# A change to a kernel

A Trainium2 kernel in Tile. Each change is traced through the code before it is run; then its result is given, and at the end why.

## The inputs

From the reference program:

~~~python
D_MODEL = 1024
BATCH = 1
SEQ = 1024
DEPTH = 2
GRID_W = 64
CTX_LEN = 256
N_MIXERS = 2
HEAD_DIM = 64
NORM_EPS = 1e-6
ATTN_SCALE = HEAD_DIM ** -0.5
A_HEADS = 16
A_KV_HEADS = 4
A_GROUP = A_HEADS // A_KV_HEADS
A_WIDTH = A_HEADS * HEAD_DIM
A_KV_WIDTH = A_KV_HEADS * HEAD_DIM
A_IN = 2 * A_WIDTH + 2 * A_KV_WIDTH
ROPE_THETA = 10000.0
ROPE_AXIS_DIM = HEAD_DIM // 2
ROPE_HALF = ROPE_AXIS_DIM // 2
Q_BLOCK = 128
B_HEADS = 16
B_WIDTH = B_HEADS * HEAD_DIM
B_IN = 4 * B_WIDTH
WIN_R = 8
WIN_C = 16
N_A_LAYERS = (DEPTH + N_MIXERS - 1) // N_MIXERS
N_B_LAYERS = DEPTH // N_MIXERS
kernel_name = "hybrid_gqa_natten_prefix_dit"
_drawn_inputs = setup_inputs
def setup_inputs(seed: int = 0) -> dict:
    key = jax.random.key(seed)
    ks = jax.random.split(key, 20)
    f32 = jnp.float32
    d = D_MODEL
    nrm = lambda k, shp, s: (jax.random.normal(k, shp, f32) * s)
    return {
        "x": nrm(ks[0], (BATCH, SEQ, d), 1.0),
        "c": nrm(ks[1], (BATCH, d), 1.0),
        "ctx": nrm(ks[2], (BATCH, CTX_LEN, d), 1.0),
        "c_ctx": nrm(ks[3], (d,), 1.0),
        "norm_g": 1.0 + nrm(ks[4], (DEPTH, d), 0.02),
        "w_mod": nrm(ks[5], (DEPTH, d, 3 * d), 0.5 * d ** -0.5),
        "b_mod": nrm(ks[6], (DEPTH, 3 * d), 0.01),
        "a_w_in": nrm(ks[7], (N_A_LAYERS, d, A_IN), d ** -0.5),
        "a_q_norm_g": 1.0 + nrm(ks[8], (N_A_LAYERS, HEAD_DIM), 0.02),
        "a_k_norm_g": 1.0 + nrm(ks[9], (N_A_LAYERS, HEAD_DIM), 0.02),
        "a_w_out": nrm(ks[10], (N_A_LAYERS, A_WIDTH, d), A_WIDTH ** -0.5),
        "b_w_in": nrm(ks[11], (N_B_LAYERS, d, B_IN), d ** -0.5),
        "b_rpb": nrm(ks[12], (N_B_LAYERS, B_HEADS, 2 * WIN_R - 1, 2 * WIN_C - 1), 0.02),
        "b_w_out": nrm(ks[13], (N_B_LAYERS, B_WIDTH, d), B_WIDTH ** -0.5),
        "final_norm_g": 1.0 + nrm(ks[14], (d,), 0.02),
    }
def setup_inputs(seed=0):
    import zlib
    import numpy as np
    out = dict(_drawn_inputs(seed))
    spreads = {}
    factors = {'ctx': 3.171,
     'norm_g': 8.0,
     'b_mod': 8.0,
     'a_q_norm_g': 8.0,
     'a_k_norm_g': 8.0,
     'b_rpb': 59.029,
     'final_norm_g': 8.337}
    for name, (base, spread) in spreads.items():
        noise = np.random.default_rng([zlib.crc32(name.encode()), seed]).standard_normal(out[name].shape)
        drawn = base * np.exp(spread * noise) if base else spread * noise
        out[name] = __import__('jax').numpy.asarray(drawn.astype(out[name].dtype))
    for name, factor in factors.items():
        out[name] = (out[name] * factor).astype(out[name].dtype)
    return out
~~~

## The kernel

This version passes the check below. Parts that the changes do not touch are left out, as marked.

~~~python
from contextlib import ExitStack
import numpy as np
import concourse.bass as bass
import concourse.tile as tile
from concourse import mybir
from concourse.masks import make_identity
from concourse._compat import with_exitstack
F32 = mybir.dt.float32
F16 = mybir.dt.float16
BF16 = mybir.dt.bfloat16
AF = mybir.ActivationFunctionType
ALU = mybir.AluOpType
AX = mybir.AxisListType
PSUM = bass.MemoryType.PSUM
DRAM = bass.MemoryType.DRAM
P = 128
D = 1024
KT = D // P
NX = 8
NC = 2
NT = NX + NC
TOK = NT * P
HD = 64
NH = 16
NKV = 4
EPS = 1e-6
WS = 32.0
CSH = 3.0
NEG = -1.0e30
GW, GR = 64, 16
def timeline(items):
    live = [[g, float(a), (float(b) - a) / tot, 0.0] for g, a, b, tot in items]
    while live:
        it = min(live, key=lambda e: e[1] + e[2] * e[3])
        try:
            c = next(it[0])
            it[3] += c
            yield c
        except StopIteration:
            live.remove(it)
def once(f):
    f()
    yield 1.0
def run_all(g):
    for _ in g:
        pass
@with_exitstack
def trunk_kernel(ctx, tc, x, cx, cc, norm_g, b_cols, sel_c, w_mod, b_mod, a_w_in, a_qg, a_kg, a_w_out,
                 b_w_in, rpb, rpbf, b_w_out, fin_g, cos_t, sin_t, mask_q, mask_k, out):
    nc = tc.nc
    V, S, G, T, DM = nc.vector, nc.scalar, nc.gpsimd, nc.tensor, nc.sync
    main = ctx.enter_context(tc.tile_pool(name="main", bufs=1))
    com = ctx.enter_context(tc.tile_pool(name="com", bufs=2))
    dram = ctx.enter_context(tc.tile_pool(name="dram", bufs=1, space=DRAM))
    psum = ctx.enter_context(tc.tile_pool(name="psum", bufs=2, space=PSUM))
    def ps_pj(name, dt=F32, shape=(P, 512)):
        return psum.tile(list(shape), dt, name=name, tag="pj", bufs=2)
    def ps_mx(name, dt=F32, shape=(P, 512)):
        return psum.tile(list(shape), dt, name=name, tag="mx", bufs=2)
    def ps_st(name):
        return psum.tile([P, 512], F32, name=name, tag="st", bufs=2)
    def ps_pv(name):
        return psum.tile([P, 2, 129], F32, name=name, tag="pv", bufs=2)
    start_order = ExitStack()
    start_order.enter_context(tc.manual_schedule(engines={mybir.EngineType.SP}))
    idf = main.tile([P, P], F32, name="idf")
    make_identity(nc, idf)
    id16 = main.tile([P, P], F16, name="id16")
    V.tensor_copy(id16, idf)
    mhalf = main.tile([P, 8], F32, name="mhalf")
    V.memset(mhalf, -0.5)
    cct = main.tile([P, 2 * KT], F32, name="cct")
    DM.dma_start(cct, cc)
    cth = main.tile([P, 2 * KT], F32, name="cth")
    S.activation(cth, cct, AF.Tanh, scale=0.5)
    s2 = main.tile([P, KT, 32], F32, name="s2")
    G.memset(s2, 0.0)
    V.scalar_tensor_tensor(s2[:, :, 0:2], cth.rearrange("p (a b) -> p a b", b=2), 1.0,
                           cct.rearrange("p (a b) -> p a b", b=2), op0=ALU.add, op1=ALU.mult)
    sel = main.tile([P, 2], F32, name="sel")
    DM.dma_start(sel, sel_c)
    ng = main.tile([P, 2, KT], F32, name="ng")
    DM.dma_start(ng, norm_g)
    bsc = main.tile([P, 2, 2, KT], F32, name="bsc")
    DM.dma_start(bsc, b_cols)
    gb = main.tile([P, 2, KT], F32, name="gb")
    V.scalar_tensor_tensor(gb.rearrange("p a b -> p (a b)"), bsc[:, 1].rearrange("p a b -> p (a b)"), 1.0,
                           ng.rearrange("p a b -> p (a b)"), op0=ALU.add, op1=ALU.mult)
    hg = main.tile([P, 2, KT], F32, name="hg")
    V.tensor_scalar_mul(hg, ng, 0.5)
    acol = [main.tile([P, KT, 2], F32, name=f"acol{l}") for l in range(2)]
    scol = [main.tile([P, KT, 2], F32, name=f"scol{l}") for l in range(2)]
    gate_d = dram.tile([2, 2, D], F32, name="gate_d")
    def mod_cols(l, kt, pool=None):
        if pool is not None:
            tiles = []
            for j in range(2):
                wm = pool.tile([P, 4, 2, P], F32, name=f"wm{l}{kt}{j}", tag="wm", bufs=7)
# ... lines 99 to 102 left out
        else:
            tiles = []
            for j in range(KT // 2):
                st = com.tile([P, 2, 2, P], F32, name=f"wm{l}{kt}{j}", tag="stage", bufs=4)
# ... lines 107 to 113 left out
        row = ap.tile([P, 2, P], F32, name=f"mrow{l}{kt}", tag="mrow", bufs=1)
# ... lines 115 to 118 left out
        V.tensor_scalar(acol[l][:, kt, :], pc[:, 1, :], hg[:, l, kt:kt + 1], gb[:, l, kt:kt + 1], op0=ALU.mult,
                        op1=ALU.add)
        V.tensor_scalar(scol[l][:, kt, :], pc[:, 0, :], 0.5, bsc[:, 0, l, kt:kt + 1], op0=ALU.mult, op1=ALU.add)
    def mod_gates(l):
        ps = ps_mx(f"pmg{l}")
        for step in range(KT // 2):
            for j in range(4):
                kt, n = 2 * step + j // 2, j % 2
                st = com.tile([P, 512], F32, name=f"wg{l}{step}{j}", tag="stage", bufs=4)
                DM.dma_start(st, w_mod[l, kt * P:(kt + 1) * P, 2 * D + n * 512:2 * D + n * 512 + 512])
                T.matmul(ps[32 * j:32 * j + 2, :], s2[:, kt, 0:2], st, start=step == 0, stop=step == KT // 2 - 1)
            yield 910
        for j in range(2):
            row = ap.tile([2, 512], F32, name=f"row{l}{j}", tag="row", bufs=2)
            DM.dma_start(row, b_mod[l:l + 1, 2 * D + j * 512:2 * D + j * 512 + 512].broadcast_to([2, 512]))
            for i in range(2):
                V.scalar_tensor_tensor(row, ps[64 * i + 32 * j:64 * i + 32 * j + 2, :], 0.5, row, op0=ALU.mult,
                                       op1=ALU.add)
            V.tensor_scalar_mul(row, row, 1.0 / WS)
            DM.dma_start(gate_d[l, :, j * 512:j * 512 + 512], row)
        yield 100
    def rstd_from(pool, ss, n, mul, add, tag):
        ms = pool.tile([P, 8], F32, name="ms_" + tag, tag="ms" + tag, bufs=2)
        V.tensor_scalar(ms[:, 0:n], ss, mul, add, op0=ALU.mult, op1=ALU.add)
        rs = pool.tile([P, 8], F32, name="rs_" + tag, tag="rs" + tag, bufs=2)
        G.tensor_tensor(rs[:, 0:n], ms[:, 0:n], mhalf[:, 0:n], op=ALU.pow)
        return rs
    def ln_tile(pool, xt, l, s, hi, lo, c0, nm):
        jk = pool.tile([P, D], BF16, name="xj" + nm, tag="xj", bufs=1)
        ss = pool.tile([P, 1], F32, name="lss" + nm, tag="lss", bufs=2)
        S.activation(jk, xt, AF.Square, accum_out=ss)
        rs = rstd_from(pool, ss, 1, 1.0 / D, EPS, "ln")
        V.tensor_scalar_mul(xt, xt, rs[:, 0:1])
        for hf in range(2):
# ... lines 153 to 156 left out
            tf = pool.tile([P, 4, P], F32, name=f"tf{nm}{hf}", tag="tf", bufs=2)
# ... lines 158 to 165 left out
    def load_w(wt, src_ap, kt0, nk, width, nm):
        st = com.tile([P, 512], F32, name="ws" + nm, tag="stage", bufs=4)
        ins = src_ap(st)
        h = wt[:, 0, kt0:kt0 + nk, :].rearrange("p a b -> p (a b)")
        o = wt[:, 1, kt0:kt0 + nk, :].rearrange("p a b -> p (a b)")
        S.activation(h, st, AF.Copy, scale=WS)
        V.scalar_tensor_tensor(o, st, WS, h, op0=ALU.mult, op1=ALU.subtract)
        return ins
    def proj24(ps_out, lhs, rhs):
        n = 0
        for kt in range(KT):
            for a, b in ((0, 0), (0, 1), (1, 0)):
                T.matmul(ps_out, lhs(a, kt), rhs(b, kt), start=n == 0, stop=n == 3 * KT - 1)
                n += 1
    x_hi = main.tile([P, KT, NX * P], F16, name="x_hi", tag="X0")
    x_lo = main.tile([P, KT, NX * P], F16, name="x_lo", tag="X1")
    xstage = [main.tile([P, 4, D], F32, name=f"xstage{j}", tag=f"Y{j}") for j in range(2)]
    tc.swap_default_side()
    ypool = ExitStack()
    yp = ypool.enter_context(tc.tile_pool(name="yp", bufs=1))
    oc_hi = yp.tile([P, KT, NC * P], F16, name="oc_hi")
    oc_lo = yp.tile([P, KT, NC * P], F16, name="oc_lo")
    tc.swap_default_side()
    apool = ExitStack()
    ap = apool.enter_context(tc.tile_pool(name="apool", bufs=1))
    xc_hi = ap.tile([P, KT, NC * P], F16, name="xc_hi")
    xc_lo = ap.tile([P, KT, NC * P], F16, name="xc_lo")
    k1 = ap.tile([P, NKV, TOK], F16, name="k1")
    k2 = ap.tile([P, NKV, TOK], F16, name="k2")
    v1 = ap.tile([P, NT, NKV, 129], F16, name="v1")
    G.memset(k2[64:65], 1.0)
    G.memset(v1[:, :, :, 64:65], 2.0 * WS * WS)
    gcq = ap.tile([P, NX, HD], F32, name="gcq")
    gsq = ap.tile([P, NX, HD], F32, name="gsq")
    gcol = ap.tile([P, HD], F32, name="gq")
    gks = ap.tile([P, HD], F32, name="gk")
    def hA(part, kt, t):
        if t < NX:
            return (x_hi, x_lo)[part][:, kt, t * P:(t + 1) * P]
        return (xc_hi, xc_lo)[part][:, kt, (t - NX) * P:(t - NX + 1) * P]
    def norm_rope_split(pool, psv, nt, nh, t0, gc, gs, gplain, nm):
        n = nt * nh
        qn = pool.tile([P, 4, HD], F32, name="qn" + nm, tag="qb", bufs=2)
        S.copy(qn, psv)
        sq = pool.tile([P, 4, HD], F32, name="sq" + nm, tag="qa", bufs=2)
        G.tensor_tensor(sq, qn, qn, op=ALU.mult)
        ss = pool.tile([P, 4], F32, name="qss" + nm, tag="qss", bufs=2)
        V.tensor_reduce(ss, sq, axis=AX.X, op=ALU.add)
        rs = rstd_from(pool, ss, n, 1.0 / HD, EPS * WS * WS, "q")
        V.tensor_tensor(qn, qn, rs[:, 0:n].unsqueeze(2).broadcast_to([P, n, HD]), op=ALU.mult)
        t1 = pool.tile([P, 4, HD], F32, name="t1" + nm, tag="qa", bufs=2)
        q16 = pool.tile([P, 4, 2, HD], F16, name="q16" + nm, tag="q16", bufs=2)
        if t0 < NX:
            t2 = pool.tile([P, 4, HD], F32, name="t2" + nm, tag="qc", bufs=2)
# ... lines 220 to 234 left out
    lp = lpool.enter_context(tc.tile_pool(name="lpool", bufs=1))
    gck = lp.tile([P, NX, HD], F32, name="gck")
    gsk = lp.tile([P, NX, HD], F32, name="gsk")
    wkv = lp.tile([P, 2, KT, 512], F16, name="wkv")
    def a_src(kt0, nk, ncol):
        starts = ncol
        wd = 512 // (nk * len(starts))
        step = starts[1] - starts[0] if len(starts) > 1 else wd
        def f(st):
            for j in range(nk):
                a = a_w_in[(kt0 + j) * P:(kt0 + j + 1) * P, starts[0]:starts[0] + 1]
                src = bass.AP(a.tensor, a.offset, [[2560, P], [step, len(starts)], [1, wd]])
                ins = DM.dma_start(st[:, j * (512 // nk):(j + 1) * (512 // nk)].rearrange("p (r c) -> p r c", c=wd),
                                   src)
            return ins
        return f
    ct = lp.tile([P, NX, HD], F32, name="ct")
    sn = lp.tile([P, NX, HD], F32, name="sn")
    def load_tables():
        DM.dma_start(ct, cos_t)
        DM.dma_start(sn, sin_t)
        DM.dma_start(gcol, a_qg[0:1, :].broadcast_to([P, HD]))
        DM.dma_start(gks, a_kg[0:1, :].broadcast_to([P, HD]))
        V.tensor_scalar_mul(gcol, gcol, HD ** -0.5)
        for g, c_, s_ in ((gks, gck, gsk), (gcol, gcq, gsq)):
            gv = g.unsqueeze(1).broadcast_to([P, NX, HD])
            G.tensor_tensor(c_, ct, gv, op=ALU.mult)
            G.tensor_tensor(s_, sn, gv, op=ALU.mult)
    xts = {}
    def ln_pre(t):
        xt = xstage[t // 4][:, t % 4] if t < NX else lp.tile([P, D], F32, name=f"xt{t}", tag="xt", bufs=2)
        DM.dma_start(xt, x[t * P:(t + 1) * P, :] if t < NX else cx[(t - NX) * P:(t - NX + 1) * P, :])
        jk = lp.tile([P, D], BF16, name=f"xj{t}", tag="xj", bufs=1)
        ss = lp.tile([P, 1], F32, name=f"xss{t}", tag="lss", bufs=2)
        S.activation(jk, xt, AF.Square, accum_out=ss)
        rs = rstd_from(lp, ss, 1, 1.0 / D, EPS, "ln")
        V.tensor_scalar_mul(xt, xt, rs[:, 0:1])
        xts[t] = xt
    def h_kt(t0, n, kt):
        s, hi, lo, c0 = (0, x_hi, x_lo, t0 * P) if t0 < NX else (1, xc_hi, xc_lo, 0)
        ps = ps_pj(f"pl{t0}{kt}", shape=(P, n, P))
        for j in range(n):
            T.transpose(ps[:, j, :], xts[t0 + j][:, kt * P:(kt + 1) * P], idf)
        tf = lp.tile([P, 4, P], F32, name=f"tf{t0}{kt}", tag="tf", bufs=2)
        S.activation(tf[:, 0:n], ps, AF.Identity, scale=acol[0][:, kt, s:s + 1], bias=scol[0][:, kt, s:s + 1])
        c = slice(c0, c0 + n * P)
        tv = tf[:, 0:n].rearrange("p a b -> p (a b)")
        V.tensor_copy(hi[:, kt, c], tv)
        V.tensor_tensor(lo[:, kt, c], tv, hi[:, kt, c], op=ALU.subtract)
    def kv_mm(ps, t, kt):
        for n, (a, b) in enumerate(((0, 0), (0, 1), (1, 0))):
            T.matmul(ps, hA(a, kt, t), wkv[:, b, kt, :], start=kt == 0 and n == 0, stop=kt == KT - 1 and n == 2)
# ... lines 287 to 299 left out
    def ps_kv(t):
        tag = "st" if t % 4 < 2 else "pv"
        return psum.tile([P, 512], F32, name=f"pkv{t}", tag=tag, bufs=2)
# ... lines 303 to 306 left out
    for kt in range(KT):
# ... lines 308 to 320 left out
    for kt in range(KT):
# ... lines 322 to 326 left out
        for kt in range(KT):
# ... lines 328 to 333 left out
    o_hi = main.tile([P, KT, NX * P], F16, name="oa_hi", tag="Y0")
    o_lo = main.tile([P, KT, NX * P], F16, name="oa_lo", tag="Y1")
    apool2 = ExitStack()
    aq = apool2.enter_context(tc.tile_pool(name="aq", bufs=2))
    apool3 = ExitStack()
    aj = apool3.enter_context(tc.tile_pool(name="aj", bufs=2))
    NPAIR = NH // 2
# ... lines 341 to 344 left out
    def a_load(u):
        wa[u] = aj.tile([P, 2, KT, 256], F16, name=f"wa{u}", tag="wa", bufs=2)
        for j in range(KT // 2):
            ins = load_w(wa[u], a_src(2 * j, 2, [u * P, 1536 + u * P]), 2 * j, 2, 256, f"a{u}{j}")
            if u == 3:
                hold["dma"] = ins.ins
            yield 1.0
    def a_proj(u, at):
        q16s = {}
        def mm(b):
            wt = wa[u]
            pt_ = b // 2
            if b % 2 == 0:
                n = PTN[pt_]
                pairs[(u, pt_)] = tuple(
                    aq.tile([P, 2, n * P], F16, name=f"{w}{u}{pt_}", tag=f"{w}{pt_}", bufs=2) for w in ("q1", "q2")
                ) + (aq.tile([P, n, P], F32, name=f"sz{u}{pt_}", tag=f"sz{pt_}", bufs=2),
                     [aq.tile([P, 4, 3], F32, name=f"mxp{u}{pt_}{i}", tag=f"mxp{i}", bufs=3) for i in range(2)])
            sz = pairs[(u, pt_)][2]
            ps = ps_pj(f"pa{u}{b}", shape=(P, 2, 2, P))
            for i in range(2):
# ... lines 366 to 375 left out
            th = aj.tile([P, 2 * P], F32, name=f"th{u}{b}", tag="th", bufs=2)
            zf = ps[:, 1].rearrange("p t f -> p (t f)")
            S.activation(th, zf, AF.Tanh, scale=0.5 / WS)
            o = 2 * (b % 2)
            V.scalar_tensor_tensor(sz[:, o:o + 2].rearrange("p t f -> p (t f)"), th, 1.0, zf, op0=ALU.add,
                                   op1=ALU.mult)
        def post(b):
            q1, q2 = pairs[(u, b // 2)][0:2]
            pt = ps_mx(f"pqt{u}{b}", dt=F16, shape=(P, 4, P))
            for j in range(4):
                T.transpose(pt[:, j, :], q16s[b][:, j].rearrange("p a d -> p (a d)"), id16)
            c = slice((b % 2) * 256, (b % 2) * 256 + 256)
            S.copy(q1[:, :, c].rearrange("p h (t q) -> p h t q", q=P), pt.rearrange("p (t h) q -> p h t q", h=2))
            V.tensor_copy(q2[0:64, :, c], q1[0:64, :, c])
            yield 220
        def mgen(b):
            q1, _, _, mxs = pairs[(u, b // 2)]
            g = u // 2
            for i in range(2):
                if b < NX // 2:
                    for t in (2 * (b % 2), 2 * (b % 2) + 1):
                        for ch in range(2):
                            pm = ps_mx(f"pm{u}{b}{i}{t}{ch}")
                            T.matmul(pm, q1[0:64, i, t * P:(t + 1) * P], k1[0:64, g, ch * 512:(ch + 1) * 512],
                                     start=True, stop=True)
                            V.tensor_reduce(mxs[i][:, t, ch:ch + 1], pm, axis=AX.X, op=ALU.max)
                            yield 220
                pm = ps_mx(f"pmc{u}{b}{i}", shape=(P, 2, 256))
                t0 = 2 * (b % 2)
                for j in range(2):
                    T.matmul(pm[:, j, :], q1[0:64, i, (t0 + j) * P:(t0 + j + 1) * P], k1[0:64, g, NX * P:TOK],
                             start=True, stop=True)
                V.tensor_reduce(mxs[i][:, t0:t0 + 2, 2], pm, axis=AX.X, op=ALU.max)
                yield 220
        def rows(pt_):
            q2, mxs = pairs[(u, pt_)][1], pairs[(u, pt_)][3]
            n = PTN[pt_]
            for i in range(2):
                if pt_ < 2:
                    mx = aq.tile([P, 4], F32, name=f"mx{u}{pt_}{i}", tag="mxa", bufs=2)
# ... lines 416 to 418 left out
                nm16 = aq.tile([P, 4], F16, name=f"nm{u}{pt_}{i}", tag="nm", bufs=2)
                V.tensor_scalar(nm16[:, 0:n], mx[:, 0:n], -1.0, CSH, op0=ALU.mult, op1=ALU.add)
                put_rows(nm16, q2, i, n, f"{u}{pt_}{i}")
                yield 200
        items = []
        for b in range(NT // 2):
            v = at + 0.2 * b
            items.append((mm(b), v, v + 0.2, 5120))
            items.append((post(b), v + 0.29, v + 0.30, 220))
            m = 2200 if b < 4 else 440
            items.append((mgen(b), v + 0.31, v + 0.31 + 0.2 * m / 2200, m))
            if b in (1, 3, 4):
                v += 0.52 if b < 4 else 0.36
                items.append((rows(b // 2), v, v + 0.02, 400))
        return items
    def put_rows(nm16, q2, i, ntile, nm):
        for c0 in range(0, ntile, 4):
            n = min(4, ntile - c0)
            pr = ps_mx(f"pr{nm}{c0}")
            for j in range(n):
                T.matmul(pr[64:65, j * P:(j + 1) * P], nm16[:, c0 + j:c0 + j + 1], id16, start=True, stop=True)
            S.copy(q2[64:65, i, c0 * P:(c0 + n) * P], pr[64:65, 0:n * P])
    def o_evict(pool, pv, og, ot, sz, t0, i, nm):
        oc = pool.tile([P, 2, HD], F32, name="oc" + nm, tag="oc", bufs=2)
        S.copy(oc, pv[:, :, 65:129])
        rs = pool.tile([P, 2], F32, name="ors" + nm, tag="ors", bufs=2)
        V.reciprocal(rs, pv[:, :, 64])
        V.tensor_tensor(oc, pv[:, :, 0:HD], oc, op=ALU.add)
        for t in range(2):
            V.scalar_tensor_tensor(og[:, ot + t, i * HD:(i + 1) * HD], oc[:, t], rs[:, t:t + 1],
                                   sz[:, t0 + t, i * HD:(i + 1) * HD], op0=ALU.mult, op1=ALU.mult)
    nsplit = [0]
    def p_split(hi, lo, p32, every=7):
        nsplit[0] += 1
        eng = V if nsplit[0] % every == 0 else G
        eng.tensor_tensor(lo, p32, hi, op=ALU.subtract)
    def pv_mm(pvs, hi, lo, rhs_hl, rhs_h, n, first, last):
        for t in range(n):
            o = pvs[t // 2]
            T.matmul(o[:, t % 2, :], hi[:, t * P:(t + 1) * P], rhs_hl, start=first and t % 2 == 0, stop=False)
            T.matmul(o[:, t % 2, 0:65], lo[:, t * P:(t + 1) * P], rhs_h, start=False, stop=last and t % 2 == 1)
    def o_out(og, n, hi, lo, u, c0, nm):
        po = psum.tile([P, 4, P], F32, name="po" + nm, tag="pv", bufs=2)
        for t in range(n):
            T.transpose(po[:, t, :], og[:, t, :], idf)
        c = slice(c0, c0 + n * P)
        pf = po[:, 0:n].rearrange("p t q -> p (t q)")
        S.copy(hi[:, u, c], pf)
        V.tensor_tensor(lo[:, u, c], pf, hi[:, u, c], op=ALU.subtract)
    og_t = {}
    def a_att(u, pt_):
        q1, q2, sz, _ = pairs[(u, pt_)]
        g = u // 2
        n = PTN[pt_]
        pend = []
        def flush(lag):
            while len(pend) > lag:
                pend.pop(0)()
        def p_tiles(st, nm):
            ph = aq.tile([P, 512], F16, name="ph" + nm, tag="ph", bufs=5)
            S.activation(ph, st, AF.Exp)
            p32 = aq.tile([P, 512], F32, name="pf" + nm, tag="pf", bufs=3)
            S.activation(p32, st, AF.Exp)
            pl = aq.tile([P, 512], F16, name="pl" + nm, tag="pl", bufs=5)
            p_split(ph, pl, p32, 7 if u < 7 else 2)
            return ph, pl
        og = aq.tile([P, 4, P], F32, name=f"og{u}{pt_}", tag="og", bufs=2)
        for i in range(2):
            pvs = [ps_pv(f"pv{u}{i}{pt_}{j}") for j in range(n // 2)]
            if pt_ < 2:
                for kt in range(NT):
                    st = ps_st(f"st{u}{i}{pt_}{kt}")
                    kc = slice(kt * P, (kt + 1) * P)
                    T.matmul(st, k1[:, g, kc], q1[:, i, :], start=True, stop=False)
                    T.matmul(st, k2[0:65, g, kc], q2[0:65, i, :], start=False, stop=True)
                    ph, pl = p_tiles(st, f"{u}{i}{pt_}{kt}")
                    pend.append(lambda pvs=pvs, ph=ph, pl=pl, kt=kt: pv_mm(
                        pvs, ph, pl, v1[:, kt, g, :], v1[:, kt, g, 0:65], 4, kt == 0, kt == NT - 1))
                    flush(3)
                    yield 800
            else:
                st = ps_st(f"stc{u}{i}")
                for j in range(2):
                    kc = slice((NX + j) * P, (NX + j + 1) * P)
                    o = st[:, j * 256:(j + 1) * 256]
                    T.matmul(o, k1[:, g, kc], q1[:, i, :], start=True, stop=False)
                    T.matmul(o, k2[0:65, g, kc], q2[0:65, i, :], start=False, stop=True)
                ph, pl = p_tiles(st, f"c{u}{i}")
                def cpv(pvs=pvs, ph=ph, pl=pl):
                    for j in range(2):
                        c = slice(j * 256, (j + 1) * 256)
                        pv_mm(pvs, ph[:, c], pl[:, c], v1[:, NX + j, g, :], v1[:, NX + j, g, 0:65], 2, j == 0, j == 1)
                pend.append(cpv)
                yield 800
            def fin(pvs=pvs, i=i):
                for j, pv in enumerate(pvs):
                    o_evict(aq, pv, og, 2 * j, sz, 2 * j, i, f"{u}{i}{pt_}{j}")
                if i == 1:
                    if pt_ < 2:
                        o_out(og, 4, o_hi, o_lo, u, pt_ * 512, f"{u}{pt_}")
                    else:
                        o_out(og, 2, oc_hi, oc_lo, u, 0, f"{u}c")
            pend.append(fin)
        flush(0)
        yield 800
    wout = {}
    def load_wout(src, nm):
        ws = []
        wout[nm] = ws
        for hf in range(2):
            w = main.tile([P, 2, KT, 512], F16, name=f"wo{nm}{hf}", tag=f"X{hf}")
            ws.append(w)
            for kt in range(KT):
                def f(st, kt=kt, hf=hf):
                    DM.dma_start(st, src[kt * P:(kt + 1) * P, hf * 512:(hf + 1) * 512])
                load_w(w, f, kt, 1, 512, f"o{nm}{kt}{hf}")
                yield 100
    run_all(a_load(0))
    PSH = 0.47
    AT = [u - (0.75, 0.75, 0.75, 0.75, 0.82, 0.95, 1.1, 1.3)[u] for u in range(NPAIR)]
    items = []
    for u in range(NPAIR):
        if u < NPAIR - 2:
            w = ((0, u, u + PSH, 16800), (1, u + PSH, u + 2 * PSH, 16800), (2, u + 2 * PSH, u + 1, 2400))
        else:
            v = 0.5 * (u - NPAIR + 2)
            w = ((0, 6 + v, 6.5 + v, 16800), (1, 7 + v, 7.47 + v, 16800), (2, 7.47 + v, 7.5 + v, 2400))
        for pt_, v0, v1_, c in w:
            items.append((a_att(u, pt_), v0, v1_, c))
        items += a_proj(u, AT[u])
        if u:
            items.append((a_load(u), AT[u - 1] + 0.05, AT[u - 1] + 0.5, 4))
    items.append((mod_gates(0), 0.1, 0.4, 3740))
    items.append((mod_gates(1), 1.1, 1.4, 3740))
    for kt in range(KT):
        v = 2.1 + 0.5 * kt + (0.0 if kt % 2 == 0 else -0.1)
        items.append((once(lambda kt=kt: mod_cols(1, kt)), v, v + 0.01, 1))
    opool = ExitStack()
    x1_d = dram.tile([NX * P, D], F32, name="x1_d")
    gts, x1s, ops = {}, {}, {}
    def open_out():
        apool3.close()
        tc.swap_default_side()
        ops["op"] = opool.enter_context(tc.tile_pool(name="opool", bufs=1))
        tc.swap_default_side()
    def a_out(t, halves=(0, 1), tag="st"):
        op = ops["op"]
        s = 0 if t < NX else 1
        if s not in gts:
            gts[s] = op.tile([P, D], F32, name=f"gt{s}", tag="gt", bufs=1)
            DM.dma_start(gts[s], gate_d[0, s:s + 1, :].broadcast_to([P, D]))
        if t not in x1s:
            xt = op.tile([P, D], F32, name=f"xr{t}", tag="xt", bufs=1 if t < 4 else 1)
            DM.dma_start(xt, x[t * P:(t + 1) * P, :] if t < NX else cx[(t - NX) * P:(t - NX + 1) * P, :])
            x1s[t] = (op.tile([P, D], F32, name=f"x1{t}", tag="x1", bufs=4), xt)
        x1, xt = x1s[t]
        oh, ol = (o_hi, o_lo) if t < NX else (oc_hi, oc_lo)
        c = slice(t * P, (t + 1) * P) if t < NX else slice((t - NX) * P, (t - NX + 1) * P)
        for hf in halves:
            ps = psum.tile([P, 512], F32, name=f"poa{t}{hf}", tag=tag, bufs=2)
            hc = slice(hf * 512, (hf + 1) * 512)
            w = wout["a"][hf]
            n = 0
            for kt in range(KT):
                for a, b in ((0, 0), (0, 1), (1, 0)):
                    T.matmul(ps, (oh, ol)[a][:, kt, c], w[:, b, kt, :], start=n == 0, stop=n == 3 * KT - 1)
                    n += 1
                yield 640
            V.tensor_tensor(x1[:, hc], ps, gts[s][:, hc], op=ALU.mult)
            G.tensor_tensor(x1[:, hc], x1[:, hc], xt[:, hc], op=ALU.add)
        if t < NX and halves[-1] == 1:
            DM.dma_start(x1_d[t * P:(t + 1) * P, :], x1)
    items.append((load_wout(a_w_out, "a"), 6.85, 7.0, 1600))
    items.append((once(open_out), 7.01, 7.02, 1))
    for t in range(4):
        items.append((a_out(t, tag="pj"), 7.1 + 0.25 * t, 7.35 + 0.25 * t, 10240))
    run_all(timeline(items))
    apool2.close()
    apool.close()
    bpool = ctx.enter_context(tc.tile_pool(name="bpool", bufs=1))
    hb_hi = bpool.tile([P, KT, TOK], F16, name="hb_hi")
    hb_lo = bpool.tile([P, KT, TOK], F16, name="hb_lo")
    tc.swap_default_side()
    lnpool = ExitStack()
    lnp = lnpool.enter_context(tc.tile_pool(name="lnpool", bufs=1))
    tc.swap_default_side()
    def b_ln(t):
        yield from ln_tile(lnp, x1s[t][0], 1, 0 if t < NX else 1, hb_hi, hb_lo, t * P, f"b{t}")
    for step in ("l0", "l1", "o4", "l2", "l3", "o5", "l4", "o6", "l5", "o7", "l6", "o80", "o90", "l7", "o81", "l8",
                 "o91", "l9"):
        t = int(step[1])
        if step[0] == "l":
            run_all(b_ln(t))
        elif len(step) == 2:
            run_all(a_out(t))
        else:
            run_all(a_out(t, (int(step[2]),), "st" if t == 8 else "pv"))
    lnpool.close()
    opool.close()
    ypool.close()
    bl = ctx.enter_context(tc.tile_pool(name="bl", bufs=1))
    tc.swap_default_side()
    bq = ctx.enter_context(tc.tile_pool(name="bq", bufs=2))
    mq = bl.tile([P, 5, P], BF16, name="mq")
    mk = bl.tile([P, 5, P], BF16, name="mk")
    DM.dma_start(mq, mask_q)
    DM.dma_start(mk, mask_k)
    ob_hi = main.tile([P, KT, NX * P], F16, name="ob_hi", tag="Y0")
    ob_lo = main.tile([P, KT, NX * P], F16, name="ob_lo", tag="Y1")
    toe = []
    for nm, src in (("q", rpb), ("k", rpbf)):
        td = dram.tile([GR, NH, 31, GR], F32, name="toe" + nm)
        with tc.issue_after(hold["dma"]):
            for r in range(GR):
                a = bass.AP(src.tensor, src.offset + 15 - r, [[31 * 31, NH], [31, 31], [1, GR]])
                DM.dma_start(td[r], a)
        toe.append(td)
    bpairs = {}
    tabs = {}
    hb = (hb_hi, hb_lo)
    def b_table(h, w):
        td, mk_, nm = ((toe[0], mq, "q"), (toe[1], mk, "k"))[w]
        tb = bl.tile([P, 5, P], F32, name=f"tb{nm}{h}", tag="tb" + nm, bufs=2)
        tabs[(h, w)] = tb
        flat = tb[:, 1:4].rearrange("p a b -> p (a b)")
        for c in range(8):
            DM.dma_start(flat[c * GR:(c + 1) * GR, :],
                         td[:, h].rearrange("r e k -> r (e k)")[:, (7 - c) * GR:(7 - c) * GR + 384])
        G.tensor_tensor(tb[:, 0], tb[:, 1], mk_[:, 0], op=ALU.add)
        G.tensor_tensor(tb[:, 4], tb[:, 3], mk_[:, 4], op=ALU.add)
        G.tensor_tensor(tb[:, 1:4], tb[:, 1:4], mk_[:, 1:4], op=ALU.add)
    wb = {}
    def b_load(u):
        wb[u] = main.tile([P, 2, KT, 512], F16, name=f"wb{u}", tag=f"X{u % 2}")
        for kt in range(KT):
            def src(st, kt=kt):
                a = b_w_in[kt * P:(kt + 1) * P, u * P:u * P + 1]
                DM.dma_start(st.rearrange("p (r c) -> p r c", c=P),
                             bass.AP(a.tensor, a.offset, [[4 * D, P], [D, 4], [1, P]]))
            load_w(wb[u], src, kt, 1, 512, f"b{u}{kt}")
            yield 1.0
    def b_qk(u):
        wt = wb[u]
        q1 = bq.tile([P, 2, NX * P], F16, name=f"bq1{u}", tag="q1")
        q2 = bq.tile([P, 2, NX * P], F16, name=f"bq2{u}", tag="q2")
        k1_ = bq.tile([P, 2, TOK], F16, name=f"bk1{u}", tag="k1")
        k2_ = bq.tile([P, 2, TOK], F16, name=f"bk2{u}", tag="k2")
        v1_ = bq.tile([P, NT, 2, 129], F16, name=f"bv1{u}", tag="v1")
        sz = bq.tile([P, NX, P], F32, name=f"bsz{u}", tag="sz")
        bpairs[u] = (q1, q2, k1_, k2_, v1_, sz)
        G.memset(k2_[64:65], 1.0)
        G.memset(v1_[:, :, :, 64:65], 2.0 * WS * WS)
        for which in range(2):
            for c0, n in ((0, 512), (512, 512)) + (((1024, 256),) if which else ()):
# ... lines 673 to 681 left out
                for i in range(2):
                    src = ps[i * 64:(i + 1) * 64, 0:n]
                    cs = slice(c0, c0 + n)
                    if which == 0:
                        sc = HD ** -0.5 / WS
# ... lines 687 to 695 left out
    def b_vz(u):
        wt = wb[u]
        v1_, sz = bpairs[u][4:6]
        for b in range(NT // 2):
            ps = ps_pj(f"pvz{u}{b}", shape=(P, 2, 2, P))
# ... lines 701 to 714 left out
            for j in range(2):
                vv = ps[:, 0, j].rearrange("p (h d) -> p h d", d=HD)
                S.copy(v1_[:, 2 * b + j, :, 0:HD], vv)
                V.tensor_tensor(v1_[:, 2 * b + j, :, 65:129], vv, v1_[:, 2 * b + j, :, 0:HD], op=ALU.subtract)
            if b < NX // 2:
                th = bq.tile([P, 2 * P], F32, name=f"bth{u}{b}", tag="th", bufs=1)
                zf = ps[:, 1].rearrange("p t f -> p (t f)")
                S.activation(th, zf, AF.Tanh, scale=0.5 / WS)
                V.scalar_tensor_tensor(sz[:, 2 * b:2 * b + 2].rearrange("p t f -> p (t f)"), th, 1.0, zf,
                                       op0=ALU.add, op1=ALU.mult)
    def b_max(u, i):
        q1, q2, k1_, k2_, v1_, sz = bpairs[u]
        tq = tabs[(2 * u + i, 0)]
        mn = bl.tile([P, NX], F32, name=f"bmn{u}{i}", tag="bmn", bufs=2)
        mc = bl.tile([P, NX], F32, name=f"bmc{u}{i}", tag="bmc", bufs=2)
        for t in range(NX):
# ... lines 731 to 736 left out
            jk = bl.tile([P, 3, P], BF16, name=f"jk{u}{i}{t}", tag="jk", bufs=1)
            V.tensor_tensor_reduce(jk[:, 0:n], pm[:, 0:n], tsel, op0=ALU.add, op1=ALU.max, scale=1.0,
                                   scalar=-3.0e38, accum_out=mn[:, t:t + 1])
            yield 170
# ... lines 741 to 747 left out
        V.tensor_tensor(mn, mn, mc, op=ALU.max)
        nm16 = bl.tile([P, NX], F16, name=f"bnm{u}{i}", tag="bnm", bufs=2)
        V.tensor_scalar(nm16, mn, -1.0, CSH, op0=ALU.mult, op1=ALU.add)
        put_rows(nm16, q2, i, NX, f"b{u}{i}")
        yield 300
    def b_att(u, i):
        q1, q2, k1_, k2_, v1_, sz = bpairs[u]
        tk = tabs[(2 * u + i, 1)]
        pend = []
        def flush(lag):
            while len(pend) > lag:
                pend.pop(0)()
        def s_block(kt, qc, n, nm):
            st = ps_st(nm)
            kc = slice(kt * P, (kt + 1) * P)
            T.matmul(st[:, 0:n], k1_[:, i, kc], q1[:, i, qc], start=True, stop=False)
            T.matmul(st[:, 0:n], k2_[0:65, i, kc], q2[0:65, i, qc], start=False, stop=True)
            return st
        pn = {}
        for hf in range(2):
            pvs = [ps_pv(f"bpv{u}{i}{hf}{j}") for j in range(2)]
            if i == 0:
                og_t[hf] = bl.tile([P, 4, P], F32, name=f"bog{u}{hf}", tag=f"og{hf}", bufs=1)
            og = og_t[hf]
            for j in range(2):
                st = s_block(NX + j, slice(hf * 512, (hf + 1) * 512), 512, f"bsc{u}{i}{hf}{j}")
                nm = f"{u}{i}{hf}{j}"
                ch = bl.tile([P, 512], F16, name="bch" + nm, tag="ch", bufs=2)
                S.activation(ch, st, AF.Exp)
                cf = bl.tile([P, 512], F32, name="bcf" + nm, tag="cf", bufs=2)
                S.activation(cf, st, AF.Exp)
                cl = bl.tile([P, 512], F16, name="bcl" + nm, tag="cl", bufs=2)
                p_split(ch, cl, cf)
                pend.append(lambda pvs=pvs, ch=ch, cl=cl, j=j: pv_mm(
                    pvs, ch, cl, v1_[:, NX + j, i, :], v1_[:, NX + j, i, 0:65], 4, j == 0, False))
                flush(2)
                yield 850
            for kt in (range(0, 5) if hf == 0 else range(5, 8)):
                lo_, hi_ = max(0, kt - 1), min(NX, kt + 2)
                m = hi_ - lo_
                n = m * P
                st = s_block(kt, slice(lo_ * P, hi_ * P), n, f"bsn{u}{i}{kt}")
                nm = f"{u}{i}{kt}"
                pb = bl.tile([P, 3, P], F32, name="bpn" + nm, tag="pn", bufs=2)
                sv = st[:, 0:n].rearrange("p (a b) -> p a b", b=P)
                if kt == 0:
                    V.tensor_tensor(pb[:, 0:2], sv, tk[:, 2:4], op=ALU.add)
                elif kt == 1:
                    V.tensor_tensor(pb[:, 0:3:2], sv[:, 0:3:2], tk[:, 0:4:3], op=ALU.add)
                    V.tensor_tensor(pb[:, 1], sv[:, 1], tk[:, 2], op=ALU.add)
                elif kt == 6:
                    V.tensor_tensor(pb[:, 0:3:2], sv[:, 0:3:2], tk[:, 1:5:3], op=ALU.add)
                    V.tensor_tensor(pb[:, 1], sv[:, 1], tk[:, 2], op=ALU.add)
                elif kt == 7:
                    V.tensor_tensor(pb[:, 0:2], sv, tk[:, 1:3], op=ALU.add)
                else:
                    V.tensor_tensor(pb, sv, tk[:, 1:4], op=ALU.add)
                ph = bl.tile([P, 3, P], F16, name="bph" + nm, tag="pnh", bufs=5)
                S.activation(ph[:, 0:m], pb[:, 0:m], AF.Exp)
                S.activation(pb[:, 0:m], pb[:, 0:m], AF.Exp)
                pl = bl.tile([P, 3, P], F16, name="bpl" + nm, tag="pnl", bufs=5)
                p_split(ph[:, 0:m], pl[:, 0:m], pb[:, 0:m])
                pn[kt] = (ph, pl, lo_)
                yield 320
            def fin(pvs=pvs, og=og, hf=hf):
                for j in range(2):
                    t0 = hf * 4 + 2 * j
                    todo = [(kt, t) for kt in range(NX) for t in range(2) if abs(kt - (t0 + t)) <= 1]
                    for x_, (kt, t) in enumerate(todo):
                        ph, pl, l_ = pn[kt]
                        b_ = t0 + t - l_
                        T.matmul(pvs[j][:, t, :], ph[:, b_, :], v1_[:, kt, i, :], start=False, stop=False)
                        T.matmul(pvs[j][:, t, 0:65], pl[:, b_, :], v1_[:, kt, i, 0:65], start=False,
                                 stop=x_ == len(todo) - 1)
                    o_evict(bl, pvs[j], og, 2 * j, sz, t0, i, f"b{u}{i}{hf}{j}")
                if i == 1:
                    o_out(og, 4, ob_hi, ob_lo, u, hf * 512, f"b{u}{hf}")
            pend.append(fin)
        flush(0)
        yield 2000
    C_QK, C_VZ, C_BM = 40 * 640 - 8 * 320, 8 * 10 * 320 * 3 // 3, 8 * 170 + 4 * 220 + 300
    def b_proj(u):
        return timeline([(b_qk(u), 0, 0.47, 23040), (b_vz(u), 0.47, 1, 25600),
                         (b_max(u, 0), 0.53, 0.76, C_BM), (b_max(u, 1), 0.76, 0.99, C_BM)])
    C_BP = 23040 + 25600 + 2 * C_BM
    C_BA = 4 * 850 + 8 * 320 + 2000
# ... lines 834 to 836 left out
    run_all(timeline([(b_proj(0), 0, 1, C_BP), (b_load(1), 0.2, 0.6, 8),
                      (once(lambda: b_table(0, 1)), 0.8, 0.9, 1), (once(lambda: b_table(1, 1)), 0.85, 0.9, 1)]))
    items = []
    for u in range(NPAIR):
        items.append((b_att(u, 0), u, u + 0.5, C_BA))
        items.append((b_att(u, 1), u + 0.5, u + 1, C_BA))
        if u + 1 < NPAIR:
            items.append((b_proj(u + 1), u - (0.08 if u else 0), u + 0.92, C_BP))
            for i in range(2):
                h = 2 * (u + 1) + i
                items.append((once(lambda h=h: b_table(h, 0)), u + 0.05 + 0.03 * i, u + 1, 1))
                items.append((once(lambda h=h: b_table(h, 1)), u + (0.55, 1.01)[i], u + 2, 1))
        if u + 2 < NPAIR:
            items.append((b_load(u + 2), u + 0.02, u + 0.45, 8))
    items.append((load_wout(b_w_out, "b"), 7.0, 7.5, 800))
    run_all(timeline(items))
    fp = bl
    g1 = bq.tile([P, D], F32, name="g1", tag="sz")
    DM.dma_start(g1, gate_d[1, 0:1, :].broadcast_to([P, D]))
    fg = bq.tile([P, D], F32, name="fg", tag="sz")
    DM.dma_start(fg, fin_g.broadcast_to([P, D]))
    for t in range(NX):
        xt = bq.tile([P, D], F32, name=f"xf{t}", tag="k1")
        DM.dma_start(xt, x1_d[t * P:(t + 1) * P, :])
        x2 = bq.tile([P, D], F32, name=f"x2{t}", tag="k2")
        c = slice(t * P, (t + 1) * P)
        for hf in range(2):
            ps = ps_st(f"pob{t}{hf}")
            hc = slice(hf * 512, (hf + 1) * 512)
            proj24(ps, lambda a, kt: (ob_hi, ob_lo)[a][:, kt, c], lambda b, kt: wout["b"][hf][:, b, kt, :])
            V.tensor_tensor(x2[:, hc], ps, g1[:, hc], op=ALU.mult)
            G.tensor_tensor(x2[:, hc], x2[:, hc], xt[:, hc], op=ALU.add)
        ot = bq.tile([P, D], F32, name=f"ot{t}", tag="v1")
        ss = fp.tile([P, 1], F32, name=f"fss{t}", tag="fss", bufs=2)
        S.activation(ot, x2, AF.Square, accum_out=ss)
        rs = rstd_from(fp, ss, 1, 1.0 / D, EPS, "fin")
        V.scalar_tensor_tensor(ot, x2, rs[:, 0:1], fg, op0=ALU.mult, op1=ALU.mult)
        DM.dma_start(out[t * P:(t + 1) * P, :], ot)
def _tables():
    idx = np.arange(GW * GR)
# ... lines 877 to 901 left out
    m = lambda b: np.where(b, 0.0, NEG).astype(ml_dtypes.bfloat16)
    return lay(c64), lay(s64), m(q), m(k)
def kernel(**inputs):
    import concourse.bacc as _bacc
# ... lines 906 to 936 left out
    for name, a in arrs.items():
        a = np.ascontiguousarray(a)
        arrays[f"in_{name}"] = a
        args.append(nc.dram_tensor(f"in_{name}", a.shape, _mybir.dt.from_np(a.dtype), kind="ExternalInput").ap())
    args.append(nc.dram_tensor("out_0", (GR * GW, D), _mybir.dt.float32, kind="ExternalOutput").ap())
# ... lines 942 to 947 left out
~~~

## The check

Each version is built for the chip and then run in the instruction-level simulator with its race detector on. The run must end, and the outputs must be finite and agree with the reference within bounds. A version can fail by a data race, a semaphore race, a deadlock, NaN or inf, wrong values, a read of memory that it has not written, or a refusal by the build. The simulator fills memory that was never written with NaN and refuses most reads of bytes that still belong to an earlier tile. Tile gives a tile its slot at its first write; tiles of one tag take their slots in the order in which the code first writes them, while other ready work may be reordered; a deadlock over slots is found when the kernel is built.

## Change 1, to the kernel above

~~~diff
--- before.py
+++ after.py
@@ -60,7 +60,7 @@
     def ps_st(name):
         return psum.tile([P, 512], F32, name=name, tag="st", bufs=2)
     def ps_pv(name):
-        return psum.tile([P, 2, 129], F32, name=name, tag="pv", bufs=2)
+        return psum.tile([P, 4, 65], F32, name=name, tag="pv", bufs=2)
     start_order = ExitStack()
     start_order.enter_context(tc.manual_schedule(engines={mybir.EngineType.SP}))
     idf = main.tile([P, P], F32, name="idf")
@@ -438,25 +438,23 @@
             for j in range(n):
                 T.matmul(pr[64:65, j * P:(j + 1) * P], nm16[:, c0 + j:c0 + j + 1], id16, start=True, stop=True)
             S.copy(q2[64:65, i, c0 * P:(c0 + n) * P], pr[64:65, 0:n * P])
-    def o_evict(pool, pv, og, ot, sz, t0, i, nm):
-        oc = pool.tile([P, 2, HD], F32, name="oc" + nm, tag="oc", bufs=2)
-        S.copy(oc, pv[:, :, 65:129])
-        rs = pool.tile([P, 2], F32, name="ors" + nm, tag="ors", bufs=2)
-        V.reciprocal(rs, pv[:, :, 64])
-        V.tensor_tensor(oc, pv[:, :, 0:HD], oc, op=ALU.add)
-        for t in range(2):
-            V.scalar_tensor_tensor(og[:, ot + t, i * HD:(i + 1) * HD], oc[:, t], rs[:, t:t + 1],
+    def o_evict(pool, pv, og, n, sz, t0, i, nm):
+        rs = pool.tile([P, 4], F32, name="ors" + nm, tag="ors", bufs=2)
+        V.reciprocal(rs[:, 0:n], pv[:, 0:n, 64])
+        for t in range(n):
+            V.scalar_tensor_tensor(og[:, t, i * HD:(i + 1) * HD], pv[:, t, 0:HD], rs[:, t:t + 1],
                                    sz[:, t0 + t, i * HD:(i + 1) * HD], op0=ALU.mult, op1=ALU.mult)
     nsplit = [0]
     def p_split(hi, lo, p32, every=7):
         nsplit[0] += 1
         eng = V if nsplit[0] % every == 0 else G
         eng.tensor_tensor(lo, p32, hi, op=ALU.subtract)
-    def pv_mm(pvs, hi, lo, rhs_hl, rhs_h, n, first, last):
+    def pv_mm(pv, hi, lo, v, n, first, last):
         for t in range(n):
-            o = pvs[t // 2]
-            T.matmul(o[:, t % 2, :], hi[:, t * P:(t + 1) * P], rhs_hl, start=first and t % 2 == 0, stop=False)
-            T.matmul(o[:, t % 2, 0:65], lo[:, t * P:(t + 1) * P], rhs_h, start=False, stop=last and t % 2 == 1)
+            c = slice(t * P, (t + 1) * P)
+            T.matmul(pv[:, t, :], hi[:, c], v[:, 0:65], start=first and t == 0, stop=False)
+            T.matmul(pv[:, t, 0:HD], hi[:, c], v[:, 65:129], start=False, stop=False)
+            T.matmul(pv[:, t, :], lo[:, c], v[:, 0:65], start=False, stop=last and t == n - 1)
     def o_out(og, n, hi, lo, u, c0, nm):
         po = psum.tile([P, 4, P], F32, name="po" + nm, tag="pv", bufs=2)
         for t in range(n):
@@ -484,7 +482,7 @@
             return ph, pl
         og = aq.tile([P, 4, P], F32, name=f"og{u}{pt_}", tag="og", bufs=2)
         for i in range(2):
-            pvs = [ps_pv(f"pv{u}{i}{pt_}{j}") for j in range(n // 2)]
+            pvs = ps_pv(f"pv{u}{i}{pt_}")
             if pt_ < 2:
                 for kt in range(NT):
                     st = ps_st(f"st{u}{i}{pt_}{kt}")
@@ -493,7 +491,7 @@
                     T.matmul(st, k2[0:65, g, kc], q2[0:65, i, :], start=False, stop=True)
                     ph, pl = p_tiles(st, f"{u}{i}{pt_}{kt}")
                     pend.append(lambda pvs=pvs, ph=ph, pl=pl, kt=kt: pv_mm(
-                        pvs, ph, pl, v1[:, kt, g, :], v1[:, kt, g, 0:65], 4, kt == 0, kt == NT - 1))
+                        pvs, ph, pl, v1[:, kt, g, :], 4, kt == 0, kt == NT - 1))
                     flush(3)
                     yield 800
             else:
@@ -507,12 +505,11 @@
                 def cpv(pvs=pvs, ph=ph, pl=pl):
                     for j in range(2):
                         c = slice(j * 256, (j + 1) * 256)
-                        pv_mm(pvs, ph[:, c], pl[:, c], v1[:, NX + j, g, :], v1[:, NX + j, g, 0:65], 2, j == 0, j == 1)
+                        pv_mm(pvs, ph[:, c], pl[:, c], v1[:, NX + j, g, :], 2, j == 0, j == 1)
                 pend.append(cpv)
                 yield 800
             def fin(pvs=pvs, i=i):
-                for j, pv in enumerate(pvs):
-                    o_evict(aq, pv, og, 2 * j, sz, 2 * j, i, f"{u}{i}{pt_}{j}")
+                o_evict(aq, pvs, og, n, sz, 0, i, f"{u}{i}{pt_}")
                 if i == 1:
                     if pt_ < 2:
                         o_out(og, 4, o_hi, o_lo, u, pt_ * 512, f"{u}{pt_}")
@@ -535,19 +532,16 @@
                 yield 100
     run_all(a_load(0))
     PSH = 0.47
-    AT = [u - (0.75, 0.75, 0.75, 0.75, 0.82, 0.95, 1.1, 1.3)[u] for u in range(NPAIR)]
-    items = []
+    first = 0.75
+    items = a_proj(0, -first)
+    items.append((a_load(1), -0.5, -0.2, 4))
     for u in range(NPAIR):
-        if u < NPAIR - 2:
-            w = ((0, u, u + PSH, 16800), (1, u + PSH, u + 2 * PSH, 16800), (2, u + 2 * PSH, u + 1, 2400))
-        else:
-            v = 0.5 * (u - NPAIR + 2)
-            w = ((0, 6 + v, 6.5 + v, 16800), (1, 7 + v, 7.47 + v, 16800), (2, 7.47 + v, 7.5 + v, 2400))
-        for pt_, v0, v1_, c in w:
-            items.append((a_att(u, pt_), v0, v1_, c))
-        items += a_proj(u, AT[u])
-        if u:
-            items.append((a_load(u), AT[u - 1] + 0.05, AT[u - 1] + 0.5, 4))
+        for pt_, v, c in ((0, u, 16800), (1, u + PSH, 16800), (2, u + 2 * PSH, 2400)):
+            items.append((a_att(u, pt_), v, v + (PSH if pt_ < 2 else 1 - 2 * PSH), c))
+        if u + 1 < NPAIR:
+            items += a_proj(u + 1, u + 1 - first)
+        if u + 2 < NPAIR:
+            items.append((a_load(u + 2), u + 0.5, u + 0.95, 4))
     items.append((mod_gates(0), 0.1, 0.4, 3740))
     items.append((mod_gates(1), 1.1, 1.4, 3740))
     for kt in range(KT):
@@ -588,10 +582,10 @@
             G.tensor_tensor(x1[:, hc], x1[:, hc], xt[:, hc], op=ALU.add)
         if t < NX and halves[-1] == 1:
             DM.dma_start(x1_d[t * P:(t + 1) * P, :], x1)
-    items.append((load_wout(a_w_out, "a"), 6.85, 7.0, 1600))
-    items.append((once(open_out), 7.01, 7.02, 1))
+    items.append((load_wout(a_w_out, "a"), 7.3, 7.47, 1600))
+    items.append((once(open_out), 7.471, 7.48, 1))
     for t in range(4):
-        items.append((a_out(t, tag="pj"), 7.1 + 0.25 * t, 7.35 + 0.25 * t, 10240))
+        items.append((a_out(t, tag="pj"), 7.5 + 0.25 * t, 7.75 + 0.25 * t, 10240))
     run_all(timeline(items))
     apool2.close()
     apool.close()
@@ -765,7 +759,7 @@
             return st
         pn = {}
         for hf in range(2):
-            pvs = [ps_pv(f"bpv{u}{i}{hf}{j}") for j in range(2)]
+            pvs = ps_pv(f"bpv{u}{i}{hf}")
             if i == 0:
                 og_t[hf] = bl.tile([P, 4, P], F32, name=f"bog{u}{hf}", tag=f"og{hf}", bufs=1)
             og = og_t[hf]
@@ -779,7 +773,7 @@
                 cl = bl.tile([P, 512], F16, name="bcl" + nm, tag="cl", bufs=2)
                 p_split(ch, cl, cf)
                 pend.append(lambda pvs=pvs, ch=ch, cl=cl, j=j: pv_mm(
-                    pvs, ch, cl, v1_[:, NX + j, i, :], v1_[:, NX + j, i, 0:65], 4, j == 0, False))
+                    pvs, ch, cl, v1_[:, NX + j, i, :], 4, j == 0, False))
                 flush(2)
                 yield 850
             for kt in (range(0, 5) if hf == 0 else range(5, 8)):
@@ -810,16 +804,14 @@
                 pn[kt] = (ph, pl, lo_)
                 yield 320
             def fin(pvs=pvs, og=og, hf=hf):
-                for j in range(2):
-                    t0 = hf * 4 + 2 * j
-                    todo = [(kt, t) for kt in range(NX) for t in range(2) if abs(kt - (t0 + t)) <= 1]
-                    for x_, (kt, t) in enumerate(todo):
-                        ph, pl, l_ = pn[kt]
-                        b_ = t0 + t - l_
-                        T.matmul(pvs[j][:, t, :], ph[:, b_, :], v1_[:, kt, i, :], start=False, stop=False)
-                        T.matmul(pvs[j][:, t, 0:65], pl[:, b_, :], v1_[:, kt, i, 0:65], start=False,
-                                 stop=x_ == len(todo) - 1)
-                    o_evict(bl, pvs[j], og, 2 * j, sz, t0, i, f"b{u}{i}{hf}{j}")
+                todo = [(kt, t) for kt in range(NX) for t in range(hf * 4, hf * 4 + 4) if abs(kt - t) <= 1]
+                for x_, (kt, t) in enumerate(todo):
+                    ph, pl, l_ = pn[kt]
+                    o, v = pvs[:, t % 4, :], v1_[:, kt, i, :]
+                    T.matmul(o, ph[:, t - l_, :], v[:, 0:65], start=False, stop=False)
+                    T.matmul(o[:, 0:HD], ph[:, t - l_, :], v[:, 65:129], start=False, stop=False)
+                    T.matmul(o, pl[:, t - l_, :], v[:, 0:65], start=False, stop=x_ == len(todo) - 1)
+                o_evict(bl, pvs, og, 4, sz, hf * 4, i, f"b{u}{i}{hf}")
                 if i == 1:
                     o_out(og, 4, ob_hi, ob_lo, u, hf * 512, f"b{u}{hf}")
             pend.append(fin)
~~~

### Trace

1. Hunks in order.
   - `ps_pv` goes from `[P, 2, 129]` to `[P, 4, 65]` F32, tag `pv`, bufs 2.
   - `o_evict` drops the `oc` tile, takes `n`, and reads PSUM directly. `ors` becomes `[P, 4]`.
   - `pv_mm` writes one tile with three matmuls per t.
   - `a_att` and its `cpv` and `fin` use one `pvs` tile.
   - The schedule drops `AT`. Projections start at u - 0.75, loads at u - 1.5, and attention now takes plain order for u = 6, 7.
   - `load_wout` moves to 7.3, `open_out` to 7.471, and `a_out` to 7.5 and later.
   - `b_att` uses one `pvs` tile, and `fin` runs one `todo` over four tiles.

2. Bank size. 4 * 65 * 4 = 1040 bytes, inside one 2 KiB bank. Tag `pv` also holds `po` (`[P, 4, P]`, 2048 bytes) and `pkv` (2048 bytes), so its slot stays one bank. Tags pj, mx, st and pv at two each make 8 banks. Widest output is `pv[:, 3, :]`, columns 195 to 259.

3. Do the four groups in one bank clear each other's bits? The only `start` is `first and t == 0`.
   - With kt = 0, t = 0, the hi matmul clears the bank's bits and writes columns 0..64. The next, `pv[:, t, 0:HD]`, finds bits set and adds. The lo matmul adds on 0..64.
   - With t = 1, columns 65..129 have clear bits, so the first matmul overwrites and the next two add. t = 2 and 3 go the same way.
   - With kt = 5, all bits are set and everything adds. With kt = 9 likewise, with `stop` on t = 3.
   
   The Trainium skill's PSUM page allows exactly this: `first_mm` only on the first matmul in the bank, and later groups on disjoint columns. `last_mm` has no effect on hardware.

4. Is the arithmetic kept? Before, columns 0..63 held (hi+lo)·v_hi and 65..128 held hi·v_lo, added afterwards. Now hi·v[0:65], hi·v[65:129] and lo·v[0:65] land in the same 64 columns. Column 64 gets (hi+lo)·2·WS·WS as before, because the middle matmul is only `0:HD` wide. `v[:, 65:129]` is 64 wide, so shapes match. The denominator is unchanged.

5. `cpv`, n = 2: for j = 0, t = 0 starts and t = 1 overwrites on clear bits. For j = 1 everything adds, and `stop` falls on t = 1. `ph[:, c]` is 256 wide and (t + 1) * P reaches 256. Tiles 2 and 3 are not written, so are they read? `o_evict(aq, pvs, og, n, ...)` has n = 2, with `rs[:, 0:n]`, `pv[:, 0:n, 64]` and `range(n)`. No unwritten column is read, and `o_out(og, 2, ...)` transposes only two.

6. `o_evict` operands: VectorE takes one PSUM tensor (`pv[:, t, 0:HD]`), an SBUF scalar `rs` and an SBUF tensor `sz`, and writes SBUF. That is within the one-PSUM-input rule. `reciprocal` reads a stepped PSUM column at 4-byte addresses. `sz[:, t0 + t]` has t0 = 0 for A (tile of n) and hf * 4 for B (tile of NX, up to 7). `og[:, t]` equals the former `ot + t`. In `fin` of `a_att`, `n` is `PTN[pt_]` and is never rebound. Names `ors` and `pv{u}{i}{pt_}` stay unique.

7. Slot order of tag `pv` in `a_att`. With lag 3, i = 0's last three `pv_mm` and its `fin` pop before i = 1's first `pv_mm`, so one `pv` tile is open at a time, or one `po` after it. `po` waits on `og`, which comes from an eviction already written. With two slots nothing waits on a later tile.

8. B `fin`. hf = 0: t = 0..3, kt = 0..4; those `pn` exist. For kt = 4, l_ = 3, t = 3 gives block 0. hf = 1: t = 4..7, kt = 3..7; kt = 3 with l_ = 2 and t = 4 gives block 2. kt = 7, l_ = 6, t = 7 gives block 1, m = 2. `pvs[:, t % 4, :]` gives 0..3.
   Context matmuls for j = 0 open the bank before `fin` adds. Each t gets kt in {t-1, t, t+1} clipped, as before.

9. `pnh` has 5 slots. Is kt = 5 written before the readers of kt = 0? In hf = 1, `flush(2)` after j = 0 pops two `pv_mm`. After j = 1 it pops `fin` of hf = 0, ahead of kt = 5. Tiles 5, 6, 7 then replace 0, 1, 2, while 3 and 4 stay until the second `fin`. No cycle arises.

10. Projection before attention. at = u - 0.75.
    - `rows(0)`: v = at + 0.2 + 0.52, so u - 0.03 to u - 0.01; `a_att(u, 0)` starts at u.
    - `rows(1)`: at + 1.12 = u + 0.37 to 0.39, before u + 0.47.
    - `rows(2)`: at + 1.16 = u + 0.41 to 0.43, before u + 0.94.
    
    For u = 0 the values equal the old ones. For u = 7 they are 6.97, 7.37 and 7.41. `rows` has omitted lines, but its printed yields sum to 400, matching its total.

11. Weights. `a_load(1)` runs -0.5 to -0.2 and `a_proj(1)` starts at 0.25. `a_load(u + 2)` runs u + 0.5 to u + 0.95, and its projection starts at u + 1.25. The slot of `wa[u]` is last read by `mm(4)`, ending at u + 0.25. So each load follows the old readers and precedes the new ones. `a_load(7)` comes from u = 5, and every u from 1 to 7 is loaded. `hold["dma"]` is set at 1.5 to 1.95, before the toe loads use it.

12. Double buffers of `aq`: `q10` of u + 2 is first written at `post(0)`, u + 1.54, while its slot's reader `a_att(u, 0)` ends at u + 0.47. `mxp` of u + 1 begins at u + 0.56, after `rows(2)` of u. `pmg0` holds one mx slot over 0.1 to 0.4, `pmg1` one over 1.1 to 1.4, and the other uses of mx finish inside a step, so the second slot circulates.

13. Tags X0 and X1. `load_wout` now starts at 7.3. Are `x_hi` and `x_lo` still read? `mm(3)` of u = 7 ends at 6.25 + 0.8 = 7.05, and `mm(4)` ends at 7.25. The load is emitted after both and takes 16 yields of 100 = 1600, ending by 7.47.

14. `open_out` at 7.471 closes `aj`. The last `aj` users of u = 7 would be `mm(4)` (7.25) and `post(4)` (7.34), which reads `q16s`. `rows` and attention print `aq`. The close comes after them, and `aj` sits above `aq` in the stack. Pool sizes after that only shrink, since `oc` (512 bytes a buffer) goes.

15. `a_out(0..3)` from 7.5 reads columns 0..511 of `o_hi` and `o_lo`. The last writer is `a_att(7, 0)`, whose `flush(0)` runs at 7 + 0.47 * 16000 / 16800 = 7.448. That is ahead of 7.5, so no read precedes its write. Its `pj` slots have no other user after 7.25. `oc_hi` for u = 7 is written by 8.0 inside the same timeline, before the `o80` step. `gate_d[0]` is written at about 0.4.

16. DMA waits. The xr loads wait on the single `xt` slot, freed by the `G.tensor_tensor` of the preceding tile, which depends only on earlier DMAs. Whether SP is still in manual order sits in omitted lines, but either way emission order has producers first. No remaining printed text uses `AT`.

17. Weighing. No fault was found. The riskiest new access is four interleaved accumulation groups in one bank, closed by `start=first and t == 0`. Next is `a_out` on `o_hi`, closed by the move to `7.5 + 0.25 * t` behind 7.448. The forecast is that the check passes, with a small remainder for hidden lines and slot scheduling.

Verdict before the run: it passes the check (chance of passing: 90 in 100).

### Result

The version passed the check.

## Why change 1 passed

A near version read memory that it had not written, or went out of bounds:

~~~text
RuntimeError: Attempt to read data for sbuf tensor q200_1206 (id: 225) accessed memory that's potentially conflicting with
  - wkv_127 (line 238, id: 38)
~~~

From that version to this one (the hunks that bear on the fault; 10 others are left out):

~~~diff
--- before.py
+++ after.py
@@ -536,17 +533,14 @@
     run_all(a_load(0))
     PSH = 0.47
-    AT = [u - (0.75, 0.75, 0.75, 0.75, 0.82, 0.95, 1.1, 1.3)[u] for u in range(NPAIR)]
-    items = []
+    first = 0.75
+    items = a_proj(0, -first)
+    items.append((a_load(1), -0.5, -0.2, 4))
     for u in range(NPAIR):
-        if u < NPAIR - 2:
-            w = ((0, u, u + PSH, 16800), (1, u + PSH, u + 2 * PSH, 16800), (2, u + 2 * PSH, u + 1, 2400))
-        else:
-            v = 0.5 * (u - NPAIR + 2)
-            w = ((0, 6 + v, 6.5 + v, 16800), (1, 7 + v, 7.47 + v, 16800), (2, 7.47 + v, 7.5 + v, 2400))
-        for pt_, v0, v1_, c in w:
-            items.append((a_att(u, pt_), v0 - 0.05, v1_ - 0.05, c))
-        items += a_proj(u, AT[u])
-        if u:
-            items.append((a_load(u), AT[u - 1] + 0.05, AT[u - 1] + 0.5, 4))
+        for pt_, v, c in ((0, u, 16800), (1, u + PSH, 16800), (2, u + 2 * PSH, 2400)):
+            items.append((a_att(u, pt_), v, v + (PSH if pt_ < 2 else 1 - 2 * PSH), c))
+        if u + 1 < NPAIR:
+            items += a_proj(u + 1, u + 1 - first)
+        if u + 2 < NPAIR:
+            items.append((a_load(u + 2), u + 0.5, u + 0.95, 4))
     items.append((mod_gates(0), 0.1, 0.4, 3740))
     items.append((mod_gates(1), 1.1, 1.4, 3740))
~~~

The ordering that the near version broke is the one on the row `q2[64:65]`. Only `put_rows`, called from `rows`, writes it, and `a_att` reads it in `T.matmul(st, k2[0:65, g, kc], q2[0:65, i, :], ...)`. Tile orders accesses as the code traces them, so `rows(0)` must be emitted first. For u = 0 it gets -0.75 + 0.2 + 0.52 = -0.03 to -0.01. This version starts `a_att(0, 0)` at v = 0, leaving 0.01.

The near version used `items.append((a_att(u, pt_), v0 - 0.05, v1_ - 0.05, c))`. Attention for u = 0 then started at -0.05, ahead of -0.03. The message's `q200` is `q2` with u = 0 and `pt_` = 0, and the read met bytes of `wkv`, an earlier tile. The message names the tiles, not the row; row 64 follows from the printed writes, since `post(0)` and `post(1)` had already written rows 0 to 63. The kernel before change 1 had no shift there, so 0 stood behind -0.01 as well.

The deciding rule, a refused read of another tile's bytes, is the message's; the order comes from the code. The merged PSUM bank holds through `start=first and t == 0`: one bit-clearing matmul, then disjoint columns, as the Trainium skill allows.

On a chip. No chip run of this version is shown, and a pass in the simulator leaves that open.

The trace in hindsight. The forecast was right. Step 10 decided it: it set `rows(0)` at u - 0.03 to u - 0.01 against attention at u, the order the near version broke. Steps 3 to 5 closed the shared bank.

Step 16 is false: the `G.tensor_tensor` that frees `xt` "depends only on earlier DMAs". It also reads `x1`, which `V.tensor_tensor` writes from `ps`, so it depends on the matmuls over `wout` and `o_hi` or `o_lo`.

Step 10 leaned on left-out lines of `rows`, and step 16 left the SP order open. The result settles for the simulator that slots, pool closing and SP order cause no failure.

To carry over. When a change moves start values of interleaved generators, compute for each tile row the trace position of its writer and its first reader; a row filled by a separate late step, like `q2[64:65]`, can be overtaken by a shift of 0.05.
